# A change to a kernel

A Trainium2 kernel in Tile. Each change is traced through the code before it is run; then its result is given, and at the end why.

## The inputs

From the reference program:

~~~python
D_MODEL = 1024
BATCH = 1
SEQ = 512
DEPTH = 2
CHUNK = 64
Q_BLOCK = 128
PLE_DIM = 256
RMS_EPS = 1e-6
SB_HEADS = 8
SB_HEAD_DIM = 64
SB_WIDTH = SB_HEADS * SB_HEAD_DIM
DA_HEADS = 4
DA_HEAD_DIM = 64
DA_V_DIM = 2 * DA_HEAD_DIM
DA_QK_WIDTH = DA_HEADS * 2 * DA_HEAD_DIM
DA_WIDTH = DA_HEADS * DA_V_DIM
ROPE_THETA = 500000.0
ROPE_DIM = DA_HEAD_DIM // 4
N_GROUPS = 4
EXPERTS_PER_GROUP = 8
N_EXPERTS = N_GROUPS * EXPERTS_PER_GROUP
TOP_K = 2
EXPERT_HIDDEN = 256
MOE_BLOCK = 256
IN_SIZES = (SB_WIDTH, SB_WIDTH, SB_WIDTH, DA_QK_WIDTH, DA_QK_WIDTH, DA_WIDTH, D_MODEL, D_MODEL)
IN_WIDTH = sum(IN_SIZES)
IN_OFFSETS = tuple(int(o) for o in np.cumsum(IN_SIZES)[:-1])
kernel_name = "hybrid_stickbreak_diffattn_hmoe_block"
_drawn_inputs = setup_inputs
def setup_inputs(seed: int = 0) -> dict:
    key = jax.random.key(seed)
    ks = jax.random.split(key, 26)
    D = D_MODEL
    def nrm(k, shape, scale):
        return jax.random.normal(k, shape, jnp.float32) * scale
    def gain(k, shape):
        return 1.0 + 0.02 * jax.random.normal(k, shape, jnp.float32)
    offset = jax.random.randint(ks[2], (BATCH, 1), 0, 4096, dtype=jnp.int32)
    positions = (offset + jnp.arange(SEQ, dtype=jnp.int32)[None, :]).astype(jnp.int32)
    return {
        "x": nrm(ks[0], (BATCH, SEQ, D), 1.0),
        "p": nrm(ks[1], (DEPTH, BATCH, SEQ, PLE_DIM), 1.0),
        "positions": positions,
        "g_mix": gain(ks[3], (DEPTH, D)),
        "w_in": nrm(ks[4], (DEPTH, D, IN_WIDTH), D ** -0.5),
        "lam_q1": nrm(ks[5], (DEPTH, DA_HEAD_DIM), 0.1),
        "lam_k1": nrm(ks[6], (DEPTH, DA_HEAD_DIM), 0.1),
        "lam_q2": nrm(ks[7], (DEPTH, DA_HEAD_DIM), 0.1),
        "lam_k2": nrm(ks[8], (DEPTH, DA_HEAD_DIM), 0.1),
        "g_subln": gain(ks[9], (DEPTH, DA_V_DIM)),
        "w_br_a": nrm(ks[10], (DEPTH, SB_WIDTH, D), SB_WIDTH ** -0.5),
        "w_br_b": nrm(ks[11], (DEPTH, DA_WIDTH, D), DA_WIDTH ** -0.5),
        "w_o": nrm(ks[12], (DEPTH, D, D), D ** -0.5),
        "g_ffn": gain(ks[13], (DEPTH, D)),
        "w_router_group": nrm(ks[14], (DEPTH, D, N_GROUPS), D ** -0.5),
        "b_router_group": nrm(ks[15], (DEPTH, N_GROUPS), 0.01),
        "w_router_expert": nrm(ks[16], (DEPTH, D, N_EXPERTS), D ** -0.5),
        "b_router_expert": nrm(ks[17], (DEPTH, N_EXPERTS), 0.01),
        "w_exp_gate": nrm(ks[18], (DEPTH, N_EXPERTS, D, EXPERT_HIDDEN), D ** -0.5),
        "w_exp_up": nrm(ks[19], (DEPTH, N_EXPERTS, D, EXPERT_HIDDEN), D ** -0.5),
        "w_exp_down": nrm(ks[20], (DEPTH, N_EXPERTS, EXPERT_HIDDEN, D), EXPERT_HIDDEN ** -0.5),
        "g_ple": gain(ks[21], (DEPTH, D)),
        "w_ple": nrm(ks[22], (DEPTH, PLE_DIM, D), PLE_DIM ** -0.5),
        "w_ple_gate": nrm(ks[23], (DEPTH, D, D), D ** -0.5),
        "g_final": gain(ks[24], (D,)),
    }
def setup_inputs(seed=0):
    import zlib
    import numpy as np
    out = dict(_drawn_inputs(seed))
    spreads = {}
    factors = {'b_router_group': 4.077, 'g_ple': 15.944, 'g_final': 8.113, 'b_router_expert': 2.849}
    for name, (base, spread) in spreads.items():
        noise = np.random.default_rng([zlib.crc32(name.encode()), seed]).standard_normal(out[name].shape)
        drawn = base * np.exp(spread * noise) if base else spread * noise
        out[name] = __import__('jax').numpy.asarray(drawn.astype(out[name].dtype))
    for name, factor in factors.items():
        out[name] = (out[name] * factor).astype(out[name].dtype)
    return out
~~~

## The kernel

This version passes the check below. Parts that the changes do not touch are left out, as marked.

~~~python
import math
from contextlib import ExitStack
import numpy as np
import concourse.bass as bass
import concourse.tile as tile
from concourse import mybir
from concourse.bass import ds
from concourse._compat import with_exitstack
F32 = mybir.dt.float32
F32R = mybir.dt.float32r
BF = mybir.dt.bfloat16
I32 = mybir.dt.int32
AF = mybir.ActivationFunctionType
OP = mybir.AluOpType
AX = mybir.AxisListType
PSUM = bass.MemoryType.PSUM
DRAM = bass.MemoryType.DRAM
L = 2
S = 512
D = 1024
NT = S // 128
KT = D // 128
EPS = 1e-6
NG = 4
EG = 8
NE = NG * EG
HID = 256
CAP = 64
# ... lines 29 to 34 stand in the diff
PAIRED = [(0, 0), (0, 1), (1, 0), (1, 1), (0, 2), (1, 2), (0, 3), (1, 3)]
PARTS = [(0, 2), (2, 1), (3, 1)]
EXPERT_SLOTS = [0, 1, 2, 3, 15, 16, 11, 12, 10, 6, 17, 18, 5, 4, 9, 7, 8, 20]
# ... lines 38 to 44 stand in the diff
        self.hi, self.lo = hi, lo
    def __getitem__(self, key):
        return Pair(self.hi[key], self.lo[key])
@with_exitstack
def trunk(ctx: ExitStack, tc: tile.TileContext, a, out):
    nc = tc.nc
    const = ctx.enter_context(tc.tile_pool(name="const", bufs=1))
    base = -(-nc.sbuf_base // 64) * 64
    nc.alloc_sbuf_tensor("arena", [128, 19 * 2048], F32, align_bytes=64)
    taken = [0]
    ps = ctx.enter_context(tc.tile_pool(name="ps", bufs=1, space=PSUM))
    dram = ctx.enter_context(tc.tile_pool(name="dram", bufs=1, space=DRAM))
    td = dram.tile([S, D], F32, name="td")
    xd = dram.tile([S, D], F32, name="xd")
    ybuf = dram.tile([2 * S, D], F32, name="ybuf")
    odd = [False]
    places = [None]
    def at(i, shape, dt, name):
        taken[0] += 1
        return nc.alloc_sbuf_tensor_at(f"{name}{taken[0]}", shape, dt, offset=base + int(i * 8192)).ap()
    def place(i):
        if odd[0] and i < 4:
            return i + 15
        return i - 15 if odd[0] and 14 < i < 19 else i
    def slot(i, shape, dt, name):
        if i == 20:
            return places[0].tile(shape, dt, name=name, tag="s20", bufs=1)
        return at(place(i), shape, dt, name)
    def p_proj():
        return ps.tile([128, 512], F32, name="proj", tag="proj", bufs=2)
    banks_z, reader_z = [0], {}
    def p_z():
        banks_z[0] += 1
        return ps.tile([128, 512], F32, name="z", tag="z", bufs=4)
    def not_alone(first, other):
        if other is not None:
            tc.add_manual_dep(first.ins, other.ins.name,
                              mybir.DependencyInfo(mybir.DependencyClass.NoSync, mybir.DependencyReason.DATA),
                              reason="two products side by side")
    def p_av():
        return ps.tile([128, 512], F32, name="av", tag="av", bufs=2)
    def mm3(o, lhs, rhs, start, stop, **kw):
        nc.tensor.matmul(o, lhs.hi, rhs.hi, start=start, stop=False, **kw)
        nc.tensor.matmul(o, lhs.hi, rhs.lo, start=False, stop=False, **kw)
        return nc.tensor.matmul(o, lhs.lo, rhs.hi, start=False, stop=stop, **kw)
    def mm(o, lhs, rhs, n):
        for k in range(n):
            r = mm3(o, lhs(k), rhs(k), k == 0, k == n - 1)
        return r
    def warm(n):
        p = p_z()
        for i in range(n):
            last = nc.tensor.matmul(p, onesb, onesb[:, None, :].to_broadcast([128, 4, 128]), start=True, stop=True)
        return last
    def f(ap):
        return ap.bitcast(F32)
    split_lo = [None]
    def split(src, dst, scale=None, eng=nc.vector):
        if scale is None:
            r = nc.scalar.activation(dst.hi, src, AF.Copy)
            split_lo[0] = eng.tensor_tensor(dst.lo, src, f(dst.hi), op=OP.subtract)
        else:
            r = nc.scalar.activation(dst.hi, src, AF.Copy, scale=scale)
# ... lines 108 to 118 stand in the diff
    ident = const.tile([128, 128], F32, name="ident")
    nc.vector.memset(ident, 0.0)
    nc.gpsimd.affine_select(ident, ident, pattern=[[1, 128]], compare_op=OP.not_equal, fill=1.0,
                            base=0, channel_multiplier=-1)
    identb = const.tile([128, 128], BF, name="identb")
    nc.vector.tensor_copy(identb, ident)
    scr = temp.tile([128, 128], F32, name="scr")
    nc.vector.memset(scr, -1.0)
    negones = const.tile([128, 128], F32R, name="negones")
    nc.vector.tensor_copy(negones, scr)
    scr2 = temp.tile([128, 128], F32, name="scr2")
    nc.gpsimd.affine_select(scr2, scr, pattern=[[-1, 128]], compare_op=OP.is_ge, fill=0.0,
                            base=0, channel_multiplier=1)
    negtri = const.tile([128, 128], F32R, name="negtri")
    nc.vector.tensor_copy(negtri, scr2)
    ones = temp.tile([128, 128], F32, name="ones")
    nc.vector.memset(ones, 1.0)
    onesb = const.tile([128, 128], BF, name="onesb")
    nc.vector.memset(onesb, 1.0)
    later = temp.tile([128, 128], F32, name="later")
    nc.gpsimd.affine_select(later, ones, pattern=[[1, 128]], compare_op=OP.is_gt, fill=0.0,
                            base=0, channel_multiplier=-1)
    laterb = const.tile([128, 128], BF, name="laterb")
    nc.vector.tensor_copy(laterb, later)
    maskb = const.tile([128, 128], BF, name="maskb")
    nc.vector.tensor_scalar(maskb, later, -1.0, -NEG, op0=OP.add, op1=OP.mult)
    qrow = const.tile([128, 128], BF, name="qrow")
    nc.vector.memset(qrow, 0.0)
    nc.vector.memset(qrow[0:1, :64], 1.0)
    krow = const.tile([128, 128], BF, name="krow")
    nc.vector.memset(krow, 0.0)
    nc.vector.memset(krow[0:1, 64:], NEG)
    zrow = const.tile([1, NT * (NG + NE)], BF, name="zrow")
    nc.vector.memset(zrow, 0.0)
    mhalf = const.tile([128, 1], F32, name="mhalf")
    nc.vector.memset(mhalf, -0.5)
    epsc = const.tile([128, 1], F32, name="epsc")
    nc.vector.memset(epsc, EPS)
    iota32 = const.tile([128, NE], F32, name="iota32")
    nc.gpsimd.iota(iota32, pattern=[[1, NE]], base=0, channel_multiplier=0,
                   allow_small_or_imprecise_dtypes=True)
    iotas = const.tile([128, CAP + 1], F32, name="iotarow")
    nc.gpsimd.iota(iotas, pattern=[[1, CAP + 1]], base=0, channel_multiplier=0,
                   allow_small_or_imprecise_dtypes=True)
# ... lines 163 to 169 left out
    gb = const.tile([128, D], F32, name="gb")
    gcol = const.tile([128, 2, KT], F32, name="gcol")
    rs = const.tile([128, NT], F32, name="rs")
    cos = const.tile([128, NT, 8], F32, name="cos")
    sin = const.tile([128, NT, 8], F32, name="sin")
    def rotary(temp, after):
        posi = temp.tile([128, NT], I32, name="posi")
        nc.sync.dma_start(posi, a["pos"])
        with tc.issue_after(after.ins):
            angles(temp, posi)
    def angles(temp, posi):
# ... lines 181 to 201 left out
        with tc.issue_after(last_sin.ins):
            nc.scalar.preload_act_table_set("natural_log_exp_and_others")
    neglam = const.tile([128, L], F32, name="neglam")
    def lambdas():
        nc.sync.dma_start(rb, a["rb"])
        nc.sync.dma_start(sub, a["subln"])
        wide = npool.tile([128, D], F32, name="wide", tag="xs", bufs=2)
# ... lines 209 to 217 left out
        nc.scalar.activation(lsum, lsum, AF.Exp)
        nc.vector.tensor_tensor(neglam, lsum[:, :, 1], lsum[:, :, 0], op=OP.subtract)
# ... lines 220 to 225 left out
    def norm(src, gain):
        pool = npool
        ss = pool.tile([128, 1], F32, name="ss", tag="ss", bufs=4)
        xs = pool.tile([128, D], F32, name="xs", tag="xs", bufs=2)
        nc.scalar.activation(xs, src, AF.Square, accum_out=ss)
        r = pool.tile([128, 1], F32, name="r", tag="r", bufs=4)
        nc.scalar.activation(r, ss, AF.Ln, scale=1.0 / D, bias=epsc[:, 0:1])
        nc.scalar.activation(r, r, AF.Exp, scale=-0.5)
        normed[0] = nc.vector.scalar_tensor_tensor(xs, src, r, gain, op0=OP.mult, op1=OP.mult)
# ... lines 235 to 248 left out
    def turn_in(xs, hT, t):
        for h, p in transposed(xs):
            split(p, hT.t[h][:, :, t * 128:(t + 1) * 128])
    class Stream:
        def __init__(self, srcs, raws, his=(7, 8), pieces=1, first=(), eng=nc.vector, pool=(), depth=None, quick=()):
            self.pool, self.pooled = pool, None
            self.eng = eng
            self.first = first
            self.srcs, self.raw, self.low, self.done, self.i = srcs, {}, {}, {}, 0
            self.raws, self.his, self.pieces = raws, his, pieces
# ... lines 259 to 261 left out
        def load(self, i, eng=nc.sync, parts=1):
            if i < len(self.srcs) and i not in self.raw:
                src, shape = self.srcs[i][:2]
                s = self.raws[i % len(self.raws)]
                self.raw[i] = slot(s, list(shape), F32, "raw")
                self.low[i] = None if s == 20 else slot(s, list(shape), F32R, "wlo")
                for c in range(parts):
                    n = shape[1] // parts
                    self.loaded = eng.dma_start(self.raw[i][:, c * n:(c + 1) * n], src[:, c * n:(c + 1) * n])
        def apart(self, r, lows, low):
            for o in lows:
                tc.declare_no_dep(r.ins, o.ins, reason="other bytes of the chunk")
                tc.declare_no_dep(low.ins, o.ins, reason="other bytes of the chunk")
            lows.append(low)
        def split(self, i, part=None, one=None):
            if part == "lo":
                w, raw = self.done[i], self.raw[i]
                n = raw.shape[1] // self.pieces
                lows = []
                for c in range(self.pieces):
                    c = slice(c * n, (c + 1) * n)
                    if one is None:
                        r = nc.gpsimd.tensor_tensor(w.lo[:, c], raw[:, c], f(w.hi[:, c]), op=OP.subtract)
                    else:
                        r = nc.vector.scalar_tensor_tensor(w.lo[:, c], raw[:, c], one, f(w.hi[:, c]),
                                                           op0=OP.mult, op1=OP.subtract)
                    self.apart(r, lows, r)
            elif i < len(self.srcs) and i not in self.done:
                self.load(i)
                shape = list(self.srcs[i][1])
                j = self.nsplit % len(self.his)
                self.nsplit += 1
                hi = self.first[i] if i < len(self.first) else self.his[j]
                w = Pair(slot(hi, shape, F32R, "whi"), self.low[i])
                n = max(1, shape[1] // (4 if i < len(self.first) else self.pieces))
                lows = []
                for c in range(shape[1] // n):
                    eng = nc.gpsimd if (i % 3, c) in self.pool else nc.vector if (i, c) in self.quick else self.eng
                    c = slice(c * n, (c + 1) * n)
                    if part == "hi":
                        nc.scalar.activation(w.hi[:, c], self.raw[i][:, c], AF.Copy)
                    elif len(self.srcs[i]) > 2:
                        self.hi = split(self.raw[i][:, c], w[:, c], self.srcs[i][2][:, c])
                        self.apart(self.hi, lows, split_lo[0])
                    else:
                        self.hi = split(self.raw[i][:, c], w[:, c], eng=nc.vector if i < len(self.first) else eng)
                        self.lo = split_lo[0]
                        self.apart(self.hi, lows, self.lo)
                self.done[i] = w
        def get(self, ahead=1):
            self.i += 1
            for j in range(ahead + 1):
                self.split(self.i - 1 + j)
            return self.done[self.i - 1]
        def ahead(self, less=0, split=False):
            if split:
                for j in range(len(self.his) - less):
                    self.split(self.i + j)
            for i in range(self.i, min(self.i + self.depth, len(self.srcs))):
                s = [self.raws[j % len(self.raws)] for j in range(i + 1)]
                if s[-1] in s[self.i - less:-1]:
                    break
                self.load(i)
    streams = [Stream([(a["win"][l, c], (128, KT, 256)) for c in range(20)]
                      + [(a["wo"][l, c], (128, KT, 256)) for c in range(4)], (5, 4, 9), pieces=2, first=(17, 15))
               for l in range(L)]
    for l in range(L):
# ... lines 329 to 335 stand in the diff
            warm(14)
            wk = first.enter_context(tc.tile_pool(name="first", bufs=1))
            xt = [wk.tile([128, D], F32, name=f"xt{t}") for t in range(NT)]
            for t in range(NT):
                nc.sync.dma_start(xt[t], a["x"][t * 128:(t + 1) * 128, :])
                if t == 0:
                    nc.sync.dma_start(gb, a["gains"][0])
                if t < 2:
                    ws1.load(t, parts=2 - t)
            for t in range(NT):
                turn_in(norm(xt[t], gb), hT, t)
            first.close()
        work = ctx.enter_context(ExitStack())
        wk = work.enter_context(tc.tile_pool(name=f"att{l}", bufs=1))
        split_at = [None]
        turn_n = {}
        def quarter(i, n, shape, name, dt=F32):
            turn_n[name] = turn_n.get(name, -1) + 1
            k = turn_n[name] % (n * len(i))
            return at(place(i[k // n]) + k % n / n, shape, dt, name)
        def values(s):
            v = slot(s, [128, NT, 512], F32, "v")
            ws = [ws1.get(), ws1.get(0)]
            for c, t in PAIRED:
                w = ws[c]
                p = (p_av if c else p_proj)()[:, :256]
                mm(p, lambda k: hT(k, t * 128, (t + 1) * 128), lambda k: w[:, k], KT)
                split_at[0] = nc.scalar.activation(v[:, t, c * 256:(c + 1) * 256], p, AF.Copy)
                if t == NT - 1:
                    ws1.ahead(1 - c, c == 0)
            return v
        class Heads:
            def __init__(self, s, i):
                u = at(place(s) + i / 2, [128, 2, 512], F32, "qk")
                self.q, self.k = u[:, 0], u[:, 1]
            def set(self, j, p):
                if j:
                    return nc.vector.tensor_copy(self.k, p)
                return nc.scalar.activation(self.q, p, AF.Copy, scale=0.125)
            def scores(self, os, left, right, keys_left):
                x, y = (self.k, self.q) if keys_left else (self.q, self.k)
                with tc.high_priority(offset=tc.cur_priority - 10):
                    for b, o in enumerate(os):
                        r = slice(64 * b, 64 * b + 64)
# ... lines 380 to 383 left out
        def sb_qk(i):
            u = Heads(17 + i // 2, i % 2)
            w = ws1.get()
            for j in range(2):
                p = p_proj()
                mm(p, lambda k: w[:, k, j * 128:(j + 1) * 128], lambda k: hT(k), KT)
# ... lines 390 to 392 left out
        def sb_pair(qk, v, yT, pair, between=None):
# ... lines 394 to 396 left out
            for kb in range(NT - 1, -1, -1):
# ... lines 398 to 404 left out
                for b, z in enumerate(zs):
                    lt = wk.tile([128, 512], F32, name="lt", tag="lt", bufs=3)[:, :n]
                    nc.scalar.activation(lt, z, AF.Abs)
                    nc.scalar.activation(lt, lt, AF.Exp, scale=-1.0)
                    nc.scalar.activation(lt, lt, AF.Ln, bias=1.0)
# ... lines 410 to 420 left out
                    nc.vector.tensor_tensor(sp[:, 1], lt, f(sp[:, 0]), op=OP.subtract)
# ... lines 422 to 430 left out
                for b, z in enumerate(zs):
                    w = quarter((10,), 4, [128, 512], "w")[:, :n]
                    exp = reader_z[zi + b] = nc.scalar.activation(w, z, AF.Exp)
# ... lines 434 to 444 left out
            split(av, yT[:, pair, :])
# ... lines 446 to 450 left out
        units = [sb_qk(0), sb_qk(1)]
        if l == 0:
            zero = slot(13, [128, D], F32, "zero")
# ... lines 454 to 456 left out
        for pair in range(4):
            sb_pair(units[pair], v, yaT, pair, (lambda: units.append(sb_qk(len(units)))) if 0 < pair < 3 else None)
        def da_tokens(tm, w, ts):
            for t in ts:
                p = p_proj()[:, :256]
                mm(p, lambda k: hT(k, t * 128, (t + 1) * 128), lambda k: w[:, k], KT)
                nc.scalar.activation(tm[:, t], p.rearrange("p (g d) -> p g d", g=4), AF.Copy)
        def da_rope(tm, t0, t1):
# ... lines 465 to 473 left out
            nc.vector.tensor_tensor(r1, ro[:, 0], ro[:, 1], op=OP.subtract)
# ... lines 475 to 487 left out
        def da_scores(qk, j):
# ... lines 489 to 498 left out
            for m in range(2):
                reader_z[zi + m] = nc.scalar.activation(e[:, m, :n], zs[m], AF.Exp, bias=mx[:, m:m + 1],
# ... lines 501 to 508 left out
        def da_turn(e, j, aT):
# ... lines 510 to 512 left out
            reader_z[banks_z[0]] = nc.scalar.activation(
                aT[:, :j + 1, j * 128:(j + 1) * 128], p[:, :128 * (j + 1)].rearrange("p (k n) -> p k n", n=128), AF.Copy)
# ... lines 515 to 518 left out
        def da_out(av, yT, h):
# ... lines 520 to 523 left out
            nc.scalar.activation(sq, m, AF.Ln, scale=-1.0 / 128, bias=epsc[:, 0:1])
            nc.scalar.activation(sq, sq, AF.Exp, scale=-0.5)
            nc.vector.scalar_tensor_tensor(sq, av, sub[:, l:l + 1], sq, op0=OP.mult, op1=OP.mult)
            split(sq, yT[:, h, :])
# ... lines 528 to 563 left out
        wk = work.enter_context(tc.tile_pool(name=f"mrg{l}", bufs=1))
# ... lines 565 to 567 left out
        for dt in range(KT):
# ... lines 569 to 571 left out
            for j in range(2):
                p = p_proj()
                mm(p, lambda k: w[:, k, j * 128:(j + 1) * 128], lambda k: hT(k), KT)
                sigmoid(sg[j], p)
            ws1.ahead()
            for j, (yT, nm) in enumerate(((yaT, "bra"), (ybT, "brb"))):
# ... lines 578 to 581 left out
                split(raw, br)
                p = p_av()
                mm(p, lambda k: br[:, k], lambda k: yT[:, k], 4)
                nc.vector.tensor_tensor(sg[j], sg[j], p, op=OP.mult)
            nc.vector.tensor_tensor(sg[0], sg[0], sg[1], op=OP.add)
            split(sg[0], mT[dt // 4][:, dt % 4])
        x = [slot(13 + h, [128, 2, D], F32, f"x{h}") for h in range(2)]
# ... lines 589 to 593 left out
        nc.sync.dma_start(gcol, a["gcol"][l])
        nc.vector.tensor_tensor(rw, rw, gcol[:, 0, :, None].to_broadcast([128, KT, NG + NE]), op=OP.mult)
# ... lines 596 to 599 left out
        wk = routing.enter_context(tc.tile_pool(name=f"route{l}", bufs=1))
        def wt(name, shape, dt=F32):
            return (keep if name in ("idx", "dst", "gm2", "cint", "fo", "rt", "gate", "cnts", "spl", "spi", "one64") else wk).tile(shape, dt, name=name)
# ... lines 603 to 614 left out
        pr = ps.tile([128, 512], F32, name="rank", tag="av", bufs=2)
        rk = pr[:, :(NT + 1) * NE].rearrange("p (t e) -> p t e", e=NE)
        pi = ps.tile([128, 512], F32, name="places", tag="av", bufs=2)[:, :NP]
# ... lines 618 to 622 left out
        def first_max(src, m, oh, t0, t1, groups, n, nm):
            shape = [128, t1 - t0, groups, n]
            nc.vector.tensor_reduce(m, src, axis=AX.X, op=OP.max)
            eq = again(nm, shape)
            nc.vector.tensor_tensor(eq, src, m[:, :, :, None].to_broadcast(shape), op=OP.is_equal)
# ... lines 628 to 634 left out
        def route(t0, t1):
# ... lines 636 to 656 left out
            for t in range(t0, t1):
                for b in range(2):
                    nc.vector.tensor_scalar(sel[:, t, b], iotanext, own[:, t, b:b + 1], rs[:, t:t + 1],
# ... lines 660 to 678 left out
        def part(t, i, cols=None):
# ... lines 680 to 683 left out
            first = 0 if spare else 1
            if i == first:
                xs[t] = (spare or npool).tile([128, D], F32, name="xs", tag="xs", bufs=4 if spare else 2)
            if i >= first:
                cs = slice(0 if i == first else c0 * 256, (c0 + n) * 256)
                nc.gpsimd.tensor_tensor(xs[t][:, cs], x[:, t][:, cs], gb[:, cs], op=OP.mult)
        def rstd(t):
            ss = wk.tile([128, 1], F32, name="ss", tag="ss", bufs=2)
            nc.vector.tensor_reduce(ss, ssq[:, t], axis=AX.X, op=OP.add)
            r = rs[:, t:t + 1]
            nc.scalar.activation(r, ss, AF.Ln, scale=1.0 / D, bias=epsc[:, 0:1])
            nc.scalar.activation(r, r, AF.Exp, scale=-0.5)
# ... lines 696 to 716 left out
        for half in range(2):
            ws = [ws1.get(), ws1.get(0)]
            for cc, t in PAIRED if half else [(c, t) for c in range(2) for t in range(NT)]:
                w, c = ws[cc], 2 * half + cc
                p = p_proj()[:, :256]
                mm(p, lambda k: mT[k // 4][:, k % 4, t * 128:(t + 1) * 128], lambda k: w[:, k], KT)
# ... lines 723 to 742 left out
                last_act = nc.scalar.activation(xs[t], xs[t], AF.Copy, scale=r)
                nc.vector.scalar_tensor_tensor(lg[:, t], plog[:, t], r, rb[:, l], op0=OP.mult, op1=OP.add)
                last_td = nc.scalar.dma_start(td[t * 128:(t + 1) * 128, :], xs[t])
                if t == NT - 1:
                    with tc.issue_after(last_logits.ins):
                        g0 = [p_proj() for h in range(2)]
# ... lines 749 to 754 left out
                if t == NT - 1:
                    for tt in range(NT):
                        last_count = nc.tensor.matmul(rk[:, NT], onesb, fob[:, tt], start=tt == 0, stop=tt == NT - 1)
                    with tc.issue_after(last_count.ins):
# ... lines 759 to 764 left out
        ring = [gb] + [npool.tile([128, D], F32, name="ring", tag="xs", bufs=2) for i in range(2)]
        units = list(range(SPILL_AT)) + [None] + list(range(SPILL_AT, NP))
# ... lines 767 to 770 left out
        def rows(dst, place, gone):
            pf = keep.tile(list(place.shape), F32, name="pf")
            nc.vector.tensor_scalar(pf, place, BIG, 0.0, op0=OP.add, op1=OP.max)
            nc.vector.tensor_copy(dst, pf)
# ... lines 775 to 778 left out
        dst = wt("dst", [128, NP], I32)
        rows(dst, pi, idx)
# ... lines 781 to 807 left out
        def where_of(e, ix):
            return (sidx[ix is dst][:, 0:1]) if e is None else ix[:, e:e + 1]
        curT = xgs.tile([128, 2, 4, 128], F32, name="gT0", tag="dhi", bufs=1)
        curT = [curT[:, h] for h in range(2)]
        nc.vector.tensor_tensor(curT[0], g0[0].rearrange("p (k n) -> p k n", k=4),
                                gcol[:, 0, :4, None].to_broadcast([128, 4, 128]), op=OP.mult)
        for k in range(4):
            nc.scalar.activation(curT[1][:, k], g0[1][:, k * 128:(k + 1) * 128], AF.Copy, scale=gcol[:, 0, 4 + k:5 + k])
        gs = [None, fetch(units[1])]
        gx = wt("gx", [128, NT, NG])
        nc.vector.tensor_tensor(gx, lg[:, :, :NG], gmx[:, :, None].to_broadcast([128, NT, NG]), op=OP.subtract)
        nc.scalar.activation(gx, gx, AF.Exp)
# ... lines 820 to 822 left out
        nc.vector.tensor_tensor(dm, top[:, 1], top[:, 0], op=OP.subtract)
# ... lines 824 to 826 left out
        nc.scalar.activation(m2, m2, AF.Exp)
# ... lines 828 to 833 left out
        def flat(src):
            return src.rearrange("o p k n -> (o p) k n")
# ... lines 836 to 842 left out
        class Chunks:
            def __init__(self):
                self.order, self.i, self.n = [], 0, 0
                for k, u in enumerate(units):
                    last = k == len(units) - 1
                    if last:
                        self.order += [(e, 2) for e, _ in sides(units[k - 1])]
# ... lines 850 to 852 left out
                    elif k:
                        self.order += [(e, 2) for e, _ in sides(units[k - 1])]
                self.slots = expert_slots(len(self.order))
                self.tiles = []
            def load(self, eng=nc.sync):
                e, part = self.order[self.n]
                w = slot(self.slots[self.n], [128, 2, D] if part == 2 else [128, 4, 512], F32, "raw")
                self.loaded = eng.dma_start(w, chunk(e, part))
                self.tiles.append(w)
                self.n += 1
            def ahead(self, most=999):
                while self.n < min(most, len(self.order)) and self.slots[self.n] not in self.slots[self.i:self.n]:
                    if self.order[self.n][0] is None and spill[0] is None:
                        break
                    self.load()
# ... lines 868 to 872 left out
        def spilled(pool):
# ... lines 874 to 882 left out
            nc.vector.tensor_tensor(bad, bad, sp, op=OP.subtract)
            return sp, bad
        def after():
# ... lines 886 to 892 left out
            nc.vector.tensor_tensor(gm2, gm2, gl2, op=OP.subtract)
# ... lines 894 to 909 left out
        def act(wk, p, n, bufs=2):
            sg = wk.tile([128, HID], F32, name="sgm", tag="sgm", bufs=bufs)[:n]
            sigmoid(sg, p[:, :HID])
# ... lines 913 to 916 left out
        with tc.If(rv > 1), tc.tile_pool(name=f"over{l}", bufs=1) as wk:
# ... lines 918 to 926 left out
            with tc.For_i(0, NE, 1) as ev:
# ... lines 928 to 934 left out
                for t in range(NT):
# ... lines 936 to 944 left out
                    p = p_proj()
# ... lines 946 to 952 left out
                    nc.scalar.activation(hid, pt[:, :256].rearrange("p (c n) -> p c n", c=2), AF.Copy)
# ... lines 954 to 962 left out
        wk = work2.enter_context(tc.tile_pool(name=f"exp{l}", bufs=1))
        ring.append(wk.tile([128, D], F32, name="ring"))
        def turn(g, n):
            gT = []
            for h in range(2):
                gT.append(wk.tile([128, 4, 128], F32, name="gT", tag="gT", bufs=4)[:, :, :n])
# ... lines 969 to 972 left out
                src = p[:, :4 * n].rearrange("p (k n) -> p k n", k=4)
                if h:
                    nc.vector.tensor_copy(gT[h], src)
                else:
                    nc.scalar.activation(gT[h], src, AF.Copy)
            return gT
        def up(u, gT):
            p = p_proj()[:len_of(u), :]
            for h in range(2):
                ws = [we.get() for _ in sides(u)]
                for k in range(4):
                    for (_, r), w in zip(sides(u), ws):
                        first = h + k + r == 0 and whole[0]
                        with tc.issue_after(whole[0]) if first else ExitStack():
                            nc.tensor.matmul(p[r:r + CAP], gT[h][:, k, r:r + CAP], w[:, k], start=h + k == 0,
                                             stop=h + k == 4, tile_position=(0, r), skip_group_check=True)
                we.ahead()
            whole[0] = None
            return act(wk, p, len_of(u))
        def down(u, sg):
            n = len_of(u)
            ws = [we.get() for _ in sides(u)]
            pt = p_z()
            for c in range(2):
                nc.tensor.transpose(pt[:, c * n:(c + 1) * n], sg[:, c * 128:(c + 1) * 128], ident[:n, :n])
            hid = wk.tile([128, 2, 128], F32, name="hid", tag="hid", bufs=2)[:, :, :n]
            nc.scalar.activation(hid, pt[:, :2 * n].rearrange("p (c n) -> p c n", c=2), AF.Copy)
            for h in range(2):
                py = p_z()[:n, :]
                for c in range(2):
                    for (_, r), w in zip(sides(u), ws):
                        halves[0] = nc.tensor.matmul(py[r:r + CAP], hid[:, c, r:r + CAP], w[:, c, h * 512:(h + 1) * 512],
                                                     start=c == 0, stop=c == 1, tile_position=(0, r),
                                                     skip_group_check=True).ins
                yield py
            we.ahead()
        def finish(u, sg):
            y = row_place()[:len_of(u)]
            for h, py in enumerate(down(u, sg)):
                if h:
                    nc.vector.tensor_copy(y[:, 512:], py)
                else:
                    nc.scalar.activation(y[:, :512], py, AF.Copy)
            nc.gpsimd.indirect_dma_start(
                out=ybuf, out_offset=bass.IndirectOffsetOnAxis(ap=where_of(u, dst), axis=0), in_=y, in_offset=None,
                bounds_check=2 * S - 1, oob_is_err=False)
        pp = [None, None]
        halves, whole = [None], [None]
        def ple_rows():
            for t in range(NT):
                p = p_z()
                for k in range(2):
# ... lines 1025 to 1050 stand in the diff
                break
            if i:
                nxtT = turn(gs[i + 1][0], len_of(units[i + 1]))
            sg = up(u, curT)
            if not i:
                after()
                spill[0] = nc.values_load(spi[0:1, 0:1], engines=(mybir.EngineType.SP,), min_val=0, max_val=NE - 1)
                nxtT = turn(gs[1][0], len_of(units[1]))
# ... lines 1059 to 1066 stand in the diff
        token = wk.tile([128, 1], F32, name="token")
# ... lines 1068 to 1081 stand in the diff
        gT = Halves([15, 16, 17, 18], "gT")
        stored(0)
# ... lines 1084 to 1091 stand in the diff
            for h in range(2):
                p = p_z()
                for c in range(2):
                    nc.tensor.matmul(p, which[:, t * 128:(t + 1) * 128], y[:, c, h * 512:(h + 1) * 512],
                                     start=c == 0, stop=c == 1)
                xc = x[:, t][:, h * 512:(h + 1) * 512]
                nc.vector.scalar_tensor_tensor(xc, p, gl[:, t:t + 1], xc, op0=OP.mult, op1=OP.add)
            ss = npool.tile([128, 1], F32, name="ss", tag="ss", bufs=4)
            nc.scalar.activation(ygs[t][:, 0], x[:, t], AF.Square, accum_out=ss)
            r = rs[:, t:t + 1]
            nc.scalar.activation(r, ss, AF.Ln, scale=1.0 / D, bias=epsc[:, 0:1])
            nc.scalar.activation(r, r, AF.Exp, scale=-0.5)
            turn_in(x[:, t], gT, t)
        work2.close()
        nc.sync.dma_start(gb, a["gains"][3 * l + 3])
        if l + 1 < L:
            odd[0] = not odd[0]
            streams[l + 1].load(0, nc.gpsimd)
            odd[0] = not odd[0]
        work2.close()
        work.close()
        work = ctx.enter_context(ExitStack())
        wk = work.enter_context(tc.tile_pool(name=f"ple{l}", bufs=1))
        ssq = wk.tile([128, NT, 3], F32, name="ssq2")
        nc.vector.memset(ssq, 0.0)
        xs, spare = {}, wk
        for half in range(2):
            ws = [ws2.get(), ws2.get(0)]
            if half:
                if l + 1 < L:
                    odd[0] = not odd[0]
                    for i in range(2):
                        streams[l + 1].split(i)
                    odd[0] = not odd[0]
            banks = {}
            for cc, t in PAIRED:
                w, c = ws[cc], 2 * half + cc
                wide = not half or t < NT - 1
                if cc == 0 or not wide:
                    banks[t] = (p_av if (t + (cc and not wide)) % 2 else p_proj)()
                mm(banks[t][:, cc * 256:(cc + 1) * 256], lambda k: gT(k, t * 128, (t + 1) * 128), lambda k: w[:, k], KT)
                if t == NT - 1 and not half:
                    ws2.ahead(1 - cc, cc == 0)
                    if cc and l + 1 < L:
                        odd[0] = not odd[0]
                        streams[l + 1].load(1, nc.gpsimd)
                        odd[0] = not odd[0]
                if wide and cc == 0:
                    continue
                c0, n = (2 * half, 512) if wide else (c, 256)
# ... lines 1142 to 1155 stand in the diff
                    part(t, 0 if not half else c0 - 1, (c0, n // 256))
                if c == 3:
                    r = rstd(t)
                    rows = slice(t * 128, (t + 1) * 128)
                    if l + 1 < L:
                        nc.sync.dma_start(xd[rows, :], x[:, t])
                    for h in range(2):
                        half_row = xs[t][:, h * 512:(h + 1) * 512]
                        if h:
                            nc.vector.tensor_scalar(half_row, half_row, r, None, op0=OP.mult)
                        else:
                            nc.scalar.activation(half_row, half_row, AF.Copy, scale=r)
                        if l + 1 == L:
                            nc.sync.dma_start(out[rows, h * 512:(h + 1) * 512], half_row)
                    if l + 1 < L:
                        turn_in(xs[t], gT, t)
        hT = gT
        work.close()
class XTile:
    def __init__(self, halves):
        self.h = halves
    def __getitem__(self, key):
        t = key[1]
        return self.h[t // 2][:, t % 2]
def _layout(i):
    c = np.ascontiguousarray
    def cols(w, n):
        l, k, m = w.shape
        return w.reshape(l, k // 128, 128, m // n, n).transpose(0, 3, 2, 1, 4)
    w = np.asarray(i["w_in"])
    sq, sk, sv, dq, dk, dv = (w[:, :, j * 512:(j + 1) * 512] for j in range(6))
    ga, gb = w[:, :, 3072:4096], w[:, :, 4096:5120]
    def inter(p, q, n):
        l, k, m = p.shape
        return np.stack([p.reshape(l, k, m // n, n), q.reshape(l, k, m // n, n)], 3).reshape(l, k, 2 * m)
    win = np.concatenate([sv, inter(sq, sk, 128), dv, inter(dq, dk, 128), inter(ga, gb, 128)], 2)
    wg, wu = np.asarray(i["w_exp_gate"]), np.asarray(i["w_exp_up"])
    wgu = np.concatenate([wg, wu], 3).reshape(L, NE, 2, 4, 128, 2 * HID).transpose(0, 1, 2, 4, 3, 5)
    wdn = np.asarray(i["w_exp_down"]).reshape(L, NE, 2, 128, D).transpose(0, 1, 3, 2, 4)
    gains = np.stack([np.asarray(i[n])[l] for l in range(L) for n in ("g_mix", "g_ffn", "g_ple")]
                     + [np.asarray(i["g_final"])])
    gcol = np.stack([np.asarray(i[n]) for n in ("g_ffn", "g_ple")], 1)
    rw = np.concatenate([np.asarray(i["w_router_group"]), np.asarray(i["w_router_expert"])], 2)
    rb = np.concatenate([np.asarray(i["b_router_group"]), np.asarray(i["b_router_expert"])], 1)
    lam = np.stack([np.asarray(i[n]) for n in ("lam_q1", "lam_q2", "lam_k1", "lam_k2")], 1)
    return {
        "x": c(np.asarray(i["x"]).reshape(S, D)),
# ... lines 1203 to 1208 left out
        "wpg": c(cols(np.asarray(i["w_ple_gate"]), 256)),
        "wple": c(np.asarray(i["w_ple"]).reshape(L, 2, 128, D).transpose(0, 2, 1, 3)),
        "wgu": c(wgu),
        "wdn": c(wdn),
        "gains": c(np.broadcast_to(gains[:, None, :], (3 * L + 1, 128, D))),
        "subln": c(np.asarray(i["g_subln"]).T),
        "gcol": c(gcol.reshape(L, 2, KT, 128).transpose(0, 3, 1, 2)),
# ... lines 1216 to 1219 left out
def kernel(**inputs):
# ... lines 1221 to 1228 left out
    out = nc.dram_tensor("out_0_dram", (S, D), F32, kind="ExternalOutput").ap()
# ... lines 1230 to 1232 left out
    return r.results[0]["out_0_dram"].reshape(1, S, D)
~~~

## The check

Each version is built for the chip and then run in the instruction-level simulator with its race detector on. The run must end, and the outputs must be finite and agree with the reference within bounds. A version can fail by a data race, a semaphore race, a deadlock, NaN or inf, wrong values, a read of memory that it has not written, or a refusal by the build. The simulator fills memory that was never written with NaN and refuses most reads of bytes that still belong to an earlier tile. Tile gives a tile its slot at its first write; tiles of one tag take their slots in the order in which the code first writes them, while other ready work may be reordered; a deadlock over slots is found when the kernel is built. The race detector takes semaphore waits and drains, with what follows from them, as order. Queue order serves between TensorE's matmuls and transposes, except in the row-tile case below; on another engine it does not order a compute instruction's write after an earlier compute instruction's read, whatever the distance. It also counts as data races, when nothing orders them, two engines on one PSUM bank and 32-partition quadrant, reads included; two matmuls from different row tiles of one tiling mode into one bank and quadrant; and two Pool instructions in which different Q7 cores both read or both write the same 16 partitions, the cores being counted from each operand's start partition. A wait on an engine's compute instruction covers its earlier compute instructions. Most reads of SBUF or PSUM bytes last written under another tensor's name are refused, padding included.

## Change 1, to the kernel above

~~~diff
--- before.py
+++ after.py
@@ -29,6 +29,7 @@
 NP = NE // 2
 BIG = 2048.0
 NEG = -1e30
+LEAST = -87.0
 INV_FREQ = [1.0, 0.1939227432012558, 0.03760603070259094, 0.007292664609849453,
             0.0014142135623842478, 0.00027424818836152554, 5.3182957344688475e-05,
             1.0313385246263351e-05]
@@ -38,7 +39,7 @@
 SPILL_AT = 8
 LATE_SLOTS = [3, 6, 4, 7, 8, 0, 1, 2, 20, 9, 15, 16, 17, 18]
 def expert_slots(n):
-    m = n - 3 * len(LATE_SLOTS)
+    m = n - 4 * len(LATE_SLOTS)
     return [EXPERT_SLOTS[k % len(EXPERT_SLOTS)] if k < m else LATE_SLOTS[(k - m) % len(LATE_SLOTS)] for k in range(n)]
 class Pair:
     def __init__(self, hi, lo):
@@ -108,11 +109,12 @@
             split_lo[0] = nc.vector.scalar_tensor_tensor(dst.lo, src, scale, f(dst.hi), op0=OP.mult, op1=OP.subtract)
         return r
     def sigmoid(dst, src):
-        nc.scalar.activation(dst, src, AF.Abs)
+        nc.vector.tensor_scalar(dst, src, LEAST, None, op0=OP.max)
+        return squash(dst)
+    def squash(dst):
         nc.scalar.activation(dst, dst, AF.Exp, scale=-1.0)
         nc.scalar.activation(dst, dst, AF.Ln, bias=1.0)
-        nc.vector.scalar_tensor_tensor(dst, src, 0.0, dst, op0=OP.min, op1=OP.subtract)
-        return nc.scalar.activation(dst, dst, AF.Exp)
+        return nc.scalar.activation(dst, dst, AF.Exp, scale=-1.0)
     nc.scalar.preload_act_table_set("natural_log_exp_and_others")
     tmpc = ExitStack()
     temp = tmpc.enter_context(tc.tile_pool(name="temp", bufs=1, side="right"))
@@ -329,7 +331,7 @@
         std = (128, KT, 256)
         odd[0] = l % 2 == 1
         ws1 = streams[l]
-        ws2 = Stream([(a["wple"][l], (128, 2, D))] + [(a["wpg"][l, c], std, gcol[:, 1]) for c in range(4)], (10, 6, 4, 9), his=(7, 8), pieces=8, first=(5,))
+        ws2 = Stream([(a["wple"][l], (128, 2, D))] + [(a["wpg"][l, c], std, gcol[:, 1]) for c in range(4)], (10, 6, 4, 10, 9), his=(7, 8, 7, 5, 8), pieces=8, first=(5,))
         if l == 0:
             hT = Halves([0, 1, 2, 3], "hT")
             first = ExitStack()
@@ -1025,26 +1027,25 @@
                     nc.tensor.transpose(p[:, k * 128:(k + 1) * 128], praw[:, t, k * 128:(k + 1) * 128], ident)
                 split(p[:, :256].rearrange("p (k n) -> p k n", k=2), pT[:, :, t * 128:(t + 1) * 128])
             ws2.get(0)
-        def ple_product(t):
+        def ple_product(t, h):
             wp = ws2.done[0]
-            if t % 2 == 0:
+            if t % 2 == 0 and not h:
                 pp[t // 2] = slot(11 + t // 2, [128, 2, D], F32, f"pp{t // 2}")
-            for h in range(2):
-                p = p_proj()
-                with tc.issue_after(halves[0]):
-                    whole[0] = mm(p, lambda k: pT[:, k, t * 128:(t + 1) * 128], lambda k: wp[:, k, h * 512:(h + 1) * 512], 2).ins
-                nc.scalar.activation(pp[t // 2][:, t % 2, h * 512:(h + 1) * 512], p, AF.Copy)
+            p = p_proj()
+            with tc.issue_after(halves[0]):
+                whole[0] = mm(p, lambda k: pT[:, k, t * 128:(t + 1) * 128], lambda k: wp[:, k, h * 512:(h + 1) * 512], 2).ins
+            nc.scalar.activation(pp[t // 2][:, t % 2, h * 512:(h + 1) * 512], p, AF.Copy)
         last = None
         for i, u in enumerate(units):
             if i + 2 < len(units):
                 gs.append(fetch(units[i + 2]))
-            if i == len(units) - 6:
+            if i == len(units) - 10:
                 praw = slot(12, [128, NT, 256], F32, "praw")
                 nc.sync.dma_start(praw, a["p"][l])
                 pT = xgs.tile([128, 2, 2, 512], F32R, name="pT", tag="dhi", bufs=1)
                 pT = Pair(pT[:, 0], pT[:, 1])
                 ws2.load(0)
-            if i == len(units) - 5:
+            if i == len(units) - 9:
                 ple_rows()
             if i == len(units) - 1:
                 finish(*last)
@@ -1059,8 +1060,9 @@
             if last:
                 finish(*last)
             last, curT = (u, sg), nxtT
-            if i >= len(units) - 5:
-                ple_product(i - len(units) + 5)
+            k = i - len(units) + 9
+            if k >= 0:
+                ple_product(k // 2, k % 2)
         which = wk.tile([128, 512], F32R, name="which", tag="gT", bufs=4)
         tokens = wk.tile([128, 512], F32, name="tokens", tag="gT", bufs=4)
         nc.gpsimd.iota(tokens, pattern=[[1, 512]], base=0, channel_multiplier=0, allow_small_or_imprecise_dtypes=True)
@@ -1068,14 +1070,12 @@
         nc.vector.tensor_copy(token, idx[:, u:u + 1])
         nc.vector.tensor_scalar(which, tokens, token, None, op0=OP.is_equal)
         ygs = []
+        for t in range(3):
+            ws2.load(t + 1)
         for t in range(NT):
             ygs.append(slot(t, [128, 2, D], F32, "yg"))
             nc.sync.dma_start(ygs[t], ybuf.rearrange("(i t p) d -> t p i d", i=2, p=128)[t])
-            if t < 2:
-                ws2.load(t + 1)
-        ws2.split(1)
         sg = up(u, curT)
-        ws2.split(2)
         def stored(t):
             for i in range(2):
                 nc.vector.scalar_tensor_tensor(x[:, t], ygs[t][:, i], gm2[:, i, t:t + 1], x[:, t], op0=OP.mult, op1=OP.add)
@@ -1084,8 +1084,9 @@
         y = slot(20, [128, 2, D], F32R, "y")
         for h, py in enumerate(down(u, sg)):
             split(py, Pair(y[:, 0, h * 512:(h + 1) * 512], y[:, 1, h * 512:(h + 1) * 512]))
-        ws2.load(3)
         ws2.load(4)
+        ws2.split(1)
+        ws2.split(2)
         for t in range(NT):
             if t:
                 stored(t)
@@ -1142,14 +1143,9 @@
                 p = banks[t] if wide else banks[t][:, cc * 256:(cc + 1) * 256]
                 r = rs[:, t:t + 1]
                 with tc.high_priority() if not wide else ExitStack():
-                    s = wk.tile([128, 512], F32, name="ps", tag="ps", bufs=3)[:, :n]
-                    nc.scalar.activation(s, p, AF.Abs, scale=r)
-                    nc.scalar.activation(s, s, AF.Exp, scale=-1.0)
-                    nc.scalar.activation(s, s, AF.Ln, bias=1.0)
-                    z = wk.tile([128, 512], F32, name="pz", tag="pz", bufs=3)[:, :n]
-                    nc.vector.tensor_scalar(z, p, r, 0.0, op0=OP.mult, op1=OP.min)
-                    nc.vector.tensor_tensor(s, z, s, op=OP.subtract)
-                    nc.scalar.activation(s, s, AF.Exp)
+                    s = wk.tile([128, 512], F32, name="ps", tag="ps", bufs=4)[:, :n]
+                    nc.vector.tensor_scalar(s, p, r, LEAST, op0=OP.mult, op1=OP.max)
+                    squash(s)
                     cs = slice(c0 * 256, c0 * 256 + n)
                     nc.vector.tensor_tensor(s, s, pp[t // 2][:, t % 2, cs], op=OP.mult)
                     nc.vector.tensor_tensor(x[:, t][:, cs], x[:, t][:, cs], s, op=OP.add)
~~~

### Trace

1. Hunks in diff order.
- `LEAST = -87.0`: a new constant.
- `expert_slots`: the LATE part of the expert chunk order grows from 42 to 56 entries.
- `sigmoid`/`squash`: Abs is replaced by a Vector clamp from PSUM into `dst`, then Exp, Ln, Exp.
- `ws2`: raws go from (10, 6, 4, 9) to (10, 6, 4, 10, 9), and `his` from (7, 8) to (7, 8, 7, 5, 8).
- `ple_product(t, h)`: one half per call. `praw`, `pT` and `ws2.load(0)` move to i = len(units)-10, `ple_rows` to -9, and the products run for k = 0 upwards.
- After the loop: loads 1, 2, 3 move ahead of the `yg` loads, and splits 1, 2 move after `down`, beside load 4.
- PLE gate: tag `pz` goes, tag `ps` has 4 buffers, and the gate is clamp plus `squash`.

2. Sigmoid. Does the new form hold at the ends? At x = -87, exp(87) is about 6e37, which is finite in fp32. Ln gives 87 and exp(-87) is about 1.6e-38. For large positive x, exp(-x) goes to 0, Ln(1) is 0 and the result is 1. For ordinary x, exp(-ln(1+exp(-x))) is the sigmoid. `nc.vector.tensor_scalar(dst, src, LEAST, None, op0=OP.max)` has one PSUM input and an SBUF output, legal for VectorE. Closed.

3. PLE gate. `tensor_scalar(s, p, r, LEAST, op0=OP.mult, op1=OP.max)` has a [128,1] pointer scalar and an immediate. It reads `p` once and writes `s` before `squash(s)` reads it. Pool bytes per partition: previously 3 x 2048 + 3 x 2048 = 12288, now 4 x 2048 = 8192. Closed.

4. Expert slots. There are 16 ordinary units of 6 chunks and one spill unit of 3 (one side), so n = 99. Old m = 57, new m = 43. Chunks 0 to 42 use EXPERT_SLOTS. The last uses of the freed slots are 12 at chunk 25, 10 at 26, 5 at 30 and 11 at 42 (42 % 18 = 6). Chunks from 57 on keep the old slot, because 57 - 43 = 14 is one LATE period.

Is slot 12 free at i = 7 for `praw`? Iteration 0 consumes 4 chunks and iterations 1 to 6 consume 6 each, so 40 are gone. Chunk 25 is consumed. Slot 10 (`ws2.load(0)`) and slot 5 (hi of chunk 0) are free too. `pp[0]` in slot 11 is first written at i = 8, after chunk 42 is consumed in iteration 7's `up`. Closed.

5. Could `ahead` stall at the seam? Chunk 43 uses slot 3, whose earlier user is 39, consumed by iteration 6's `down` before that `ahead`. Chunks 53 and 54 (15, 16) wait for 40 and 41, consumed earlier. Each needed slot is released by a smaller chunk number. Closed.

6. Products. The loop leaves at i = 16, so i runs 8 to 15 and k runs 0 to 7: t = 0..3 with h = 0, 1. `pp` is allocated at t even and h = 0, before its writes. All eight halves are covered. Closed.

7. Moved loads. After the loop, slots 6 and 4 held chunks 86 and 87, consumed at i = 15. Slot 10 held the raw and lo of chunk 0, last read by `ple_product` k = 7, which is traced before. `ws2.load(4)` into slot 9 follows chunk 94, consumed by the last `up`. `split(1)` and `split(2)` write slots 8 and 7, whose chunks 89 and 88 are gone. Closed.

8. The length of `his` also steers `ahead`. In the PLE phase, half 0, after `get()` and `get(0)`, `self.i` = 3. At (cc, t) = (0, 3): `ws2.ahead(1, True)` runs `for j in range(len(self.his) - less): self.split(self.i + j)`. Formerly range(1): `split(3)` only. Now range(4): `split(3)`, `split(4)`, and 5 and 6 are no-ops because there are 5 sources.

`nsplit` is initialised in left-out lines. Starting at 0, `split(0)` takes j = 0 (its slot comes from `first`), then 1 takes slot 8, 2 takes 7, 3 takes 5 and 4 takes 8. Slot 8 held chunk 1's hi, and its last product (0, 3) is traced just before. Slot 7, still needed for (1, 3), is not touched.

9. Is slot 5 free at that moment? Its earlier tenant in this stream, hi of `wple`, is done. But the next layer's stream is `Stream(..., (5, 4, 9), pieces=2, first=(17, 15))`, so its source 0 goes to raws[0] = 5. Before the PLE phase, with l = 0, `streams[l + 1].load(0, nc.gpsimd)` runs. `odd` alters only slots 0 to 3 and 15 to 18, so `place(5)` = 5 both ways. The [128, 8, 256] F32 chunk fills all 8192 bytes of slot 5.

Then `split(3)` at (0, 3) of half 0 writes `w.hi` over all 8 pieces of slot 5, under a new `whi` name, before the stored chunk is consumed.

10. When is the loaded chunk read? At the start of half 1: `streams[l + 1].split(i)` for i = 0, 1. Source 0 is already in `self.raw`, so `load` does nothing and no reload happens. The split then reads `self.raw[0][:, c]`, whose bytes now were last written by `ws2`'s `whi`. It also writes `wlo` of layer 1 into slot 5 in place, and half 1's product with `ws[0]` = `done[3]` then reads `whi` from that clobbered slot.

In the version before, `split(3)` and `split(4)` alternated over 7 and 8, and slot 5 was left to the next layer after `wple`.

11. Does the unseen start of `nsplit` matter? Starting at -1, `split(4)` takes slot 5, at the same `ahead` call. Starting at 1, `split(2)` takes 5 and the load clobbers it before its products. Any of these leaves one tensor read after another name wrote its bytes.

12. Is it instead a race? These accesses are traced in program order on the same bytes; dependency tracking orders the load, the `whi` writes and the raw read. Ordering does not restore the contents.

13. Weighing. Sigmoid, slot seam, products and pool sizes close. Slot 5 is claimed by layer 1's first projection chunk and by `ws2`'s fourth split on every schedule at l = 0. The first bad access is the read of layer 1's raw chunk in half 1, of bytes that another tensor's write now owns, and such a read is refused. Wrong values would be the result only without that refusal. The forecast is a refused read of another tensor's data.

Verdict before the run: it reads memory that it has not written, or goes out of bounds (chance of passing: 4 in 100).

### Result

The version read memory that it had not written, or went out of bounds.

~~~text
RuntimeError: Attempt to read data for sbuf tensor raw273_6084 (id: 699) accessed memory that's potentially conflicting with
  - whi275_6299 (line 65, id: 711)
~~~

## Trying a fix

Step 9 found it: `raw273` is layer 1's chunk 0 in slot 5, and `whi275`, next placed after its `wlo274`, is `split(3)`. The 5 in `his` set it off. Slot 6 suits: source 1's products end just before that split.

~~~diff
--- before.py
+++ after.py
@@ -332,5 +332,5 @@
         odd[0] = l % 2 == 1
         ws1 = streams[l]
-        ws2 = Stream([(a["wple"][l], (128, 2, D))] + [(a["wpg"][l, c], std, gcol[:, 1]) for c in range(4)], (10, 6, 4, 10, 9), his=(7, 8, 7, 5, 8), pieces=8, first=(5,))
+        ws2 = Stream([(a["wple"][l], (128, 2, D))] + [(a["wpg"][l, c], std, gcol[:, 1]) for c in range(4)], (10, 6, 4, 10, 9), his=(7, 8, 7, 6, 8), pieces=8, first=(5,))
         if l == 0:
             hT = Halves([0, 1, 2, 3], "hT")
~~~

Slot 6 holds source 1's low part, last read by product (0, 3), traced just before `split(3)`. Half 1 puts layer 1's high parts in slots 2 and 0, and its raw chunks hold 5 and 4, so slot 6 stays whole. Both early splits remain. The new wait is only on finished products. Layer 1 has not yet run, so a fault hidden there is the main risk. Chance of passing: 88 in 100.

The patched version stopped with an error in the simulator.

~~~text
AssertionError: Valid range for Ln on the Scalar Engine is [-1.8446744073709552e19, 1.8446744073709552e19], got 2.7608968e21
~~~

### A second try, on top of the first

The first run stopped at `raw273` before any Ln error. This one gets to an Ln error with no refused read, so the first fault no longer shows and one it hid does. `squash` takes Ln of 1 + exp(-x), and the message bounds that operand at 1.8446744073709552e19, whose log is about 44.36. The value 2.7608968e21 is exp of about 49.4, so an input near -49.4 passed `LEAST = -87.0`; step 2 weighed only fp32 overflow. Likely it is the PLE gate, since the inputs scale `g_ple` by 15.944. The repair needs 1 + exp(-LEAST) inside that bound, and the constant serves both callers, `sigmoid` and the gate. At -44 it is about 1.29e19, and the result about 7.8e-20.

~~~diff
--- before.py
+++ after.py
@@ -30,5 +30,5 @@
 BIG = 2048.0
 NEG = -1e30
-LEAST = -87.0
+LEAST = -44.0
 INV_FREQ = [1.0, 0.1939227432012558, 0.03760603070259094, 0.007292664609849453,
             0.0014142135623842478, 0.00027424818836152554, 5.3182957344688475e-05,
~~~

Exp of 44 gives at most about 1.29e19, 30 percent under the bound and far above any rounding of Exp. Inputs under -44 now yield about 7.8e-20 instead of less, which vanishes beside the other terms. The other printed Ln calls take exp(-|x|) or a mean square and stay small. Slots and order are unchanged; the remaining risk is layer 1, which may still hide a fault. Chance of passing: 87 in 100.

The patched version passed the check.

The run bears out both edits together: slot 6 keeps layer 1's chunk whole, and `LEAST = -44.0` keeps Ln in range. The first edit was also run alone, and that run stopped at Ln; the second was not run alone, and the patched version was not run on a chip. Both early splits stay; only a lower floor for the clamp is given up. "Only on finished products" is wrong: `split(3)` may wait for (0, 3), queued just before. That the large input came from the PLE gate stays unconfirmed.

## Why change 1 failed

Two rules decide the case, the first from the check and the second from the message of the first patched run. Most reads of SBUF or PSUM bytes last written under another tensor's name are refused, this one among them: order between the two writers does not bring the chunk back, and the later split does not load it again.

The second rule is the simulator's range for Ln on the Scalar Engine, which is far narrower than fp32. The old forms were protected by `AF.Abs`: exp(-|x|) is at most 1, so Ln took at most 2, whatever the input. The clamp gave up that bound and left it to `LEAST` alone.

By the code a chip would be harmed by the first fault, since layer 1's weights would be overwritten (not run). What a chip does with Ln outside that range was not shown.

The trace in hindsight. Step 2 is false where it closes the sigmoid: it weighed fp32 overflow at -87 and not the range that Ln accepts, step 3 closed the PLE gate without weighing that range either, and step 13 repeats the closing of the sigmoid. The first failure hid this fault.

Steps 8 to 10 decided the first failure and hold, and the verdict named its kind.

The result settles the `nsplit` doubt of steps 8 and 11. The hi in slot 5 is the first tensor placed after the load, hence that of `split(3)`; a start of 1 or of -1 would put another split there. The count 99 in step 4 rested on left-out lines. The wrong product of step 10 was never reached. The patched version keeps slot 5 out of `his`.

To carry over. When a stream's list of destination slots is lengthened, recount every loop bounded by its length, and check each new slot against every tensor there that is still to be read, early loads of the next layer's stream included. When a bounded form of a function is replaced, check each intermediate against the range its activation accepts, not only against fp32.
